# A change to a kernel

A Trainium2 kernel in raw Bass. Each change is traced through the code before it is run; then its result is given, and at the end why.

## The inputs

From the reference program:

~~~python
D_MODEL = 1024
BATCH = 1
SEQ = 1024
DEPTH = 1
CHUNK = 64
BLOCK_Q = 128
N_BRANCH = 4
HEAD_DIM = 64
BRANCH_HEADS = 4
BRANCH_WIDTH = BRANCH_HEADS * HEAD_DIM
LRU_WIDTH = BRANCH_WIDTH
LRU_BLOCKS = BRANCH_HEADS
LRU_BLOCK = LRU_WIDTH // LRU_BLOCKS
LRU_C = 8.0
CONV_W = 4
SB_HEADS = BRANCH_HEADS
SB_WIDTH = BRANCH_WIDTH
GDN_HEADS = BRANCH_HEADS
GDN_WIDTH = BRANCH_WIDTH
RW_HEADS = BRANCH_HEADS
RW_WIDTH = BRANCH_WIDTH
W_LORA = 32
A_LORA = 32
G_LORA = 64
RW_LN_EPS = 64e-5
FFN_DIM = 2816
FFN_CONV_W = 3
EPS = 1e-6
LRU_IN = (LRU_WIDTH, LRU_WIDTH)
SB_IN = (SB_WIDTH, SB_WIDTH, SB_WIDTH)
GDN_IN = (GDN_WIDTH, GDN_WIDTH, GDN_WIDTH, GDN_WIDTH, GDN_HEADS, GDN_HEADS)
RW_IN = (RW_WIDTH, RW_WIDTH, RW_WIDTH, W_LORA, A_LORA, G_LORA)
MIXER_IN = (sum(LRU_IN), sum(SB_IN), sum(GDN_IN), sum(RW_IN))
IN_DIM = sum(MIXER_IN)
kernel_name = "hybrid_gated_parallel_mixer_trunk"
~~~

The reference program's inputs, by name, type and shape:

~~~text
x: float32 [1, 1024, 1024]
c: float32 [1, 1024]
norm1_g: float32 [1, 1024]
norm2_g: float32 [1, 1024]
final_g: float32 [1024]
w_ada: float32 [1, 1024, 6144]
b_ada: float32 [1, 6144]
w_in: float32 [1, 1024, 3208]
lru_conv_w: float32 [1, 4, 256]
lru_conv_b: float32 [1, 256]
lru_w_r: float32 [1, 4, 64, 64]
lru_b_r: float32 [1, 256]
lru_w_i: float32 [1, 4, 64, 64]
lru_b_i: float32 [1, 256]
lru_lambda: float32 [1, 256]
gdn_conv_w: float32 [1, 4, 768]
gdn_a_log: float32 [1, 4]
gdn_dt_bias: float32 [1, 4]
gdn_norm_g: float32 [1, 64]
rw_mu: float32 [1, 896]
rw_w0: float32 [1, 256]
rw_w_up: float32 [1, 32, 256]
rw_a0: float32 [1, 256]
rw_a_up: float32 [1, 32, 256]
rw_g_up: float32 [1, 64, 256]
rw_k_k: float32 [1, 256]
rw_k_a: float32 [1, 256]
rw_r_k: float32 [1, 4, 64]
rw_ln_g: float32 [1, 256]
rw_ln_b: float32 [1, 256]
w_branch: float32 [1, 4, 256, 1024]
w_gate: float32 [1, 4, 1024, 1024]
b_gate: float32 [1, 4, 1024]
w_out: float32 [1, 1024, 1024]
ffn_w_gate: float32 [1, 1024, 2816]
ffn_w_up: float32 [1, 1024, 2816]
ffn_conv_w: float32 [1, 3, 2816]
ffn_w_down: float32 [1, 2816, 1024]
~~~

## The kernel

This version passes the check below. Parts that the changes do not touch are left out, as marked.

~~~python
from contextlib import ExitStack
import numpy as np
import concourse.bass as bass
from concourse import mybir
F32 = mybir.dt.float32
F32R = mybir.dt.float32r
ALU = mybir.AluOpType
ACT = mybir.ActivationFunctionType
P = 128
D = 1024
S = 1024
KT = D // P
HALF = 512
NB = S // P
EPS = 1e-6
RW_LN_EPS = 64e-5
HEAD = 64
CHUNK = 64
W_COLS = 10 * P
FFN = 2816
FT = FFN // P
GT = 4
NG = FT // GT
UG = 2 * GT + 4
U_MIX, U_BR, U_OUT, U_FFN = 26, 58, 62, 70
UNITS = U_FFN + 2 * FT + 4 * NG + 2
OUT_ORDER = [0, 1, 2, "gate", 3, 4, "up", 5, 6, 7]
OUT_POS = {m: U_OUT + p for p, m in enumerate(OUT_ORDER)}
FIRST_SLOT = {"gate": 2, "up": 3}
P_TILES, P_EARLY = 20, 16
RW_TILES, GDN_TILES, L_TILE = range(10, 16), range(16, 24), 24
P_ROW = {**{10 + n: n for n in range(6)}, **{16 + n: 10 + n for n in range(6)}, 22: 18, 23: 19}
LORA_ROW = [6, 7, 8, 9, 16, 17]
SB_STEPS = [(b, hd) for b in reversed(range(NB)) for hd in range(4)]
# ... lines 35 to 48 stand in the diff
                 + ["ws"] + _SUM + ["+rw_p2", "ws", "+gd_g1"] + _SUM + ["+gd_g2", "rw_m1", "gd_m", "rw_m2"]),
    "functions": (["rw_tokVA", "rw_tokBK", "rw_x", "gd_eg", "uw"]
                  + ["+rw_sq", "+rw_ex", "+rw_ex", "+rw_ex", "+rw_dec", "+gd_sq", "+gd_bb", "+rw_ln", "+rw_rn"]
                  + ["+gd_ln", "+gd_rn", "rw_y", "gd_y2", "+gd_dt", "gd_lno", "gd_rno", "rw_y2", "rw_lno", "rw_rno"]),
# ... lines 53 to 60 stand in the diff
for _group, _labels in EVENTS.items():
    ORDER[_group] = [(_l[1:], 0) for _l in _labels if _l[0] == "+"]
    for _i in range(NB):
        ORDER[_group] += [(_l[1:], _i + 1) if _l[0] == "+" else (_l, _i) for _l in _labels if _l[0] != "+" or _i < NB - 1]
PAR = {}
_n = 0
for _name, _w in (("n1", 8), ("n2", 8), ("nf", 8), ("b_ada", 48), ("lru_cw", 8), ("lru_cb", 2), ("lru_br", 2),
                  ("lru_bi", 2), ("lru_lam", 2), ("gdn_cw", 24), ("rw_mu", 7), ("rw_w0", 2), ("rw_a0", 2),
                  ("rw_kk", 2), ("rw_ka", 2), ("rw_rk", 2), ("rw_lng", 2), ("rw_lnb", 2), ("b_gate", 32),
                  ("ffn_cw", 66), ("gdn_ng", 1), ("alog", 4), ("dtb", 4)):
    PAR[_name] = slice(_n, _n + _w)
    _n += _w
NPAR = _n
MASKS = ["ident", "tri", "suffix", "bd", "past", "npast", "reset", "ones"]
M = {n: i for i, n in enumerate(MASKS)}
CHUNK_MASKS = ["tri", "strict", "nstrict", "neg", "lv1", "lv1T", "lv2", "lv4", "lv8", "lv16", "lv32", "ident"]
CM = {n: len(MASKS) * P + i * CHUNK for i, n in enumerate(CHUNK_MASKS)}
MSK_TILES = len(MASKS) + len(CHUNK_MASKS) * CHUNK // P
def mask_table():
    r = np.arange(P)[:, None]
    c = np.arange(P)[None, :]
    same = (r // CHUNK) == (c // CHUNK)
    t = {"ident": r == c, "tri": same & (c >= r), "strict": same & (c > r), "suffix": same & (r > c),
         "bd": (r // HEAD) == (c // HEAD), "ones": (r >= 0) & (c >= 0),
         "past": c < r, "npast": c >= r, "reset": (r >= 0) & (c % CHUNK != 0)}
    for s in (1, 2, 4, 8, 16, 32):
        t[f"lv{s}"] = (r // (2 * s) == c // (2 * s)) & (r % (2 * s) >= s) & (c % (2 * s) < s)
    t["lv1T"] = t["lv1"].T
    out = {k: v.astype(np.float32) for k, v in t.items()}
    out["nstrict"] = -out["strict"]
    out["neg"] = np.where(t["tri"], 0.0, -1e30).astype(np.float32)
    own = lambda m: np.where(r < CHUNK, m[:, :CHUNK], m[:, CHUNK:])
    return np.concatenate([out[n] for n in MASKS] + [own(out[n]) for n in CHUNK_MASKS], axis=1)
def program(nc, a, out):
    ctx = ExitStack()
    with ctx:
        def sb(name, shape, dt=F32):
            return ctx.enter_context(nc.sbuf_tensor(name, shape, dt))
        sems = {}
        group_of = {label.lstrip("+"): group for group, labels in EVENTS.items() for label in labels}
        emitted = {group: 0 for group in EVENTS}
        def sem(name):
            name = group_of.get(name, name)
            if name not in sems:
                sems[name] = ctx.enter_context(nc.semaphore(name))
            return sems[name]
        def done(label, i):
            group = group_of[label]
            assert (label, i) == ORDER[group][emitted[group]], (label, i, ORDER[group][emitted[group]])
            emitted[group] += 1
            return sem(label)
        def at(label, i, nth=None):
            places = [n for n, e in enumerate(ORDER[group_of[label]]) if e == (label, i)]
            return places[-1 if nth is None else nth - 1] + 1
# ... lines 115 to 128 left out
        state = sb("state", [P, 2, 2, P])
# ... lines 130 to 146 left out
        mbank = ctx.enter_context(nc.psum_tensor("mbank", [P, 4, HALF], F32))
        gb = [gbank[:, i, :] for i in range(4)]
        mb = [mbank[:, i, :] for i in range(4)]
# ... lines 150 to 177 left out
        rw = {}
        rw["r"], rw["k"], rw["v"], rw["sw"], rw["sa"] = (pblk[:, n * 256:(n + 1) * 256] for n in range(5))
        rw["gate"] = gz[:, 0:256]
        for n_ in ("gs", "gm", "ex0", "exn", "kkr", "t1", "rn"):
            rw[n_] = xroom(256)
        for n_, c_ in (("ex1", 256), ("ar", 1024), ("bm", 256), ("km", 256), ("bt", 256), ("kt", 256), ("tokVA", 512),
                       ("tokBK", 512), ("ltr", 256), ("akt", 256), ("rbt", 256), ("rkt", 256), ("T", 256), ("TT", 256),
                       ("Y", 256), ("x", 256), ("bon", 256), ("yc", 256), ("y2", 256)):
            rw[n_] = room("rw_" + n_, c_)
        rw["y"], rw["o"] = rw["x"], rw["yc"]
        xo[0] = 0
        gd = {}
        gd["acc"], gd["z"] = pblk[:, 1280:2048], gz[:, 256:512]
        for n_, c_ in (("sq", 512), ("rn", 512), ("kn", 256), ("kbq", 512), ("qd", 256), ("eg", 256), ("vb", 256), ("kbe", 256),
                       ("kd", 256), ("ltr", 256), ("qkt", 256), ("T", 256), ("TT", 256), ("Y", 256), ("dt", 256),
                       ("bb", 512), ("o", 256), ("y2", 256), ("rno", 256)):
            gd[n_] = room("gd_" + n_, c_)
        rw["bonp"] = rw["gs"]
        ars = [rw["ar"][:, 0:512], rw["ar"][:, 512:1024]]
        uw, u_all = room("uw", 512), room("u", 512)
        rw["u"], gd["u"] = u_all[:, 0:256], u_all[:, 256:512]
# ... lines 199 to 221 left out
        def _(sp):
# ... lines 223 to 252 left out
            for t in range(2):
                cols = slice(t * P, (t + 1) * P)
# ... lines 255 to 278 left out
            def block_out(i):
                sp.wait_ge(sem("gated"), i * 4 + 4)
# ... lines 281 to 300 left out
            sp.wait_ge(sem("gated"), 4 * NB)
# ... lines 302 to 332 left out
        def _(pool):
# ... lines 334 to 337 left out
            pool.memset(state[:], 0.0).then_inc(sem("zero_set"), 1)
            pool.wait_ge(sem("zero_set"), 5)
            def split(u, slot, landed, cols=KT * P, used=None, to=None):
# ... lines 341 to 348 left out
                pieces = [slice(n * w, (n + 1) * w) for n in range(4)]
# ... lines 350 to 407 left out
        def _(pe):
# ... lines 409 to 415 left out
            def gemm(bank, slot, hf, rhs_hi, rhs_lo, ks, first=0, last=None, off=0):
                last = 3 * ks if last is None else last
                for q in range(first, last):
                    k, which = divmod(q, 3)
                    w = (w_lo if which == 2 else w_hi)[:, slot, off + k * P:off + (k + 1) * P]
# ... lines 421 to 450 left out
            def in_job(j, first=0, last=None):
                u, hf = 10 + j // 2, j % 2
                if first == 0:
                    pe.wait_ge(sem("w_split"), u + 1)
                    pe.wait_ge(sem(f"gb{2 * hf}_read"), u)
                mm = gemm(2 * hf, u % 2, hf, h_hi, h_lo, KT, first, last)
# ... lines 457 to 514 left out
            def gates(i, upto):
                while at_mm[i] < upto:
                    if at_mm[i] < 120:
                        n, q = divmod(at_mm[i], 60)
                    else:
                        n, q = 2 + (at_mm[i] - 120) // 48, (at_mm[i] - 120) % 48
                    if q == 0:
                        pe.wait_ge(sem("w_split"), i * 4 + (U_MIX + 1 + n))
                    hf, q = divmod(q, 30 if n < 2 else 24)
                    job = 2 * n + hf
                    if q < 24:
                        if q == 0:
                            pe.wait_ge(sem(f"gb{2 * hf}_read"), i * 4 + (U_MIX + n))
                        step = min(upto - at_mm[i], 24 - q)
                        mm = gemm(2 * hf, n % 2, hf, h_hi, h_lo, KT, q, q + step)
                        if q + step == 24:
                            mm.then_inc(sem(f"gb{2 * hf}_full"), 1)
                    else:
                        if q == 24 and i * 4 + job == 0:
                            for nm, c_ in (("lru_hi", 2), ("lru_lo", 2), ("sb_hi", 8), ("sb_lo", 8)):
                                pe.wait_ge(sem(nm), c_)
                        elif q == 24:
                            pe.wait_ge(sem("gated"), i * 4 + job)
                        step = min(upto - at_mm[i], 30 - q)
                        mm = gemm(1, n, hf, ra[:, 4 * n:4 * n + 2], ra[:, 4 * n + 2:4 * n + 4], 2, q - 24,
                                  q - 24 + step, KT * P)
                        if q + step == 30:
                            mm.then_inc(sem("gb1_full"), 1)
                    at_mm[i] += step
            for n in range(len(SB_STEPS) + 1):
# ... lines 545 to 551 left out
                if 0 <= t < 4:
                    gates(0, FILL_TAIL[t])
# ... lines 554 to 570 left out
            gates(0, FILL_PRE[0])
# ... lines 572 to 574 left out
            gates(0, FILL_PRE[1])
# ... lines 576 to 582 left out
            def gd_sums(i):
                pe.wait_ge(sem("gd_bb"), at("gd_bb", i))
                pe.wait_ge(sem("gd_ln"), at("gd_ln", i))
                for h in range(4):
                    for c in (slice(0, 64), slice(64, 128)):
# ... lines 588 to 592 left out
            gates(0, FILL_PRE[2])
            gd_sums(0)
            for i in range(NB):
                ar_i = ars[i % 2]
                chunks = (slice(0, 64), slice(64, 128))
                def heads(bank, lhs, rhs, signal=None, off=0, first=None):
                    for h in range(4):
                        hc = slice(h * 64, h * 64 + 64)
                        for c in chunks:
                            mm = pe.matmul(mb[bank][c, off + h * 64:off + h * 64 + 64], lhs[c, hc],
                                           m_("ident")[c, c] if rhs is None else rhs[c, hc],
                                           start=True if first is None else first and h == 0, stop=True,
                                           skip_group_check=first is not None)
                    if signal:
                        mm.then_inc(done(signal, i), 1)
                def scores(b0, key, both, signal):
                    for h in range(4):
                        r, t = 64 * (h % 2), h // 2
                        for c in chunks:
                            out_ = mb[b0 + h % 2][c, 0:256].rearrange("p (w t n) -> p w t n", w=2, t=2)[:, :, t, :]
                            rhs = both[r:r + 64, t * 256:(t + 1) * 256].rearrange("p (w n) -> p w n", w=2)[:, :, c]
                            last = pe.matmul(out_, key[r:r + 64, t * P + c.start:t * P + c.stop], rhs, start=True, stop=True)
# ... lines 615 to 620 left out
                pe.wait_ge(sem("rw_ar"), at("rw_ar", i, 2))
                for t in range(2):
                    pe.transpose(mb[3][:, t * P:(t + 1) * P], rw["v"][:, t * P:(t + 1) * P], m_("ident"))
                for t in range(2):
                    last = pe.transpose(mb[3][:, (2 + t) * P:(3 + t) * P], ar_i[:, t * 256:t * 256 + P], m_("ident"))
# ... lines 626 to 630 left out
                pe.wait_ge(sem("rw_km"), at("rw_km", i))
                scores(0, rw["km"], ar_i, "rw_p6")
                pe.wait_ge(sem("rw_tl"), at("rw_tl", i))
# ... lines 634 to 636 left out
                gates(i, FILL_S1[0])
                pe.wait_ge(sem("rw_bm"), at("rw_bm", i))
                pe.wait_ge(sem("rw_tokBK"), at("rw_tokBK", i))
                scores(2, rw["bm"], ar_i, None)
                for h in range(4):
                    r, t = 64 * (h % 2), h // 2
                    for c, other in zip(chunks, chunks[::-1]):
                        last = pe.matmul(mb[2 + h % 2][other, 256 + t * 64:320 + t * 64], rw["bm"][r:r + 64, t * P + c.start:t * P + c.stop],
                                         ar_i[r:r + 64, t * 256 + c.start:t * 256 + c.stop], start=True, stop=True)
                last.then_inc(done("rw_p7", i), 1)
                pe.wait_ge(sem("rw_akt"), at("rw_akt", i, 2))
                for h in range(4):
                    r, t = 64 * (h % 2), h // 2
                    for c, other in zip(chunks, chunks[::-1]):
                        last = pe.matmul(mb[h % 2][other, t * 64:t * 64 + 64], ar_i[r:r + 64, t * 256 + c.start:t * 256 + c.stop],
                                         rw["bm"][r:r + 64, t * P + c.start:t * P + c.stop], start=True, stop=True)
                last.then_inc(done("rw_p8", i), 1)
                pe.wait_ge(sem("gd_dtm"), at("gd_dtm", i))
                pe.wait_ge(sem("rw_bonp"), at("rw_bonp", i))
                pe.matmul(gb[3][:, 0:256], m_("bd"), rw["bonp"], start=True, stop=True).then_inc(done("rw_p3", i), 1)
                gates(i, FILL_S1[1])
                pe.wait_ge(sem("rw_ltr"), at("rw_ltr", i, 3))
                heads(3, rw["akt"], rw["tokVA"], "rw_r1")
                pe.wait_ge(sem("rw_bon"), at("rw_bon", i))
                for t in range(4):
                    last = pe.matmul(gb[3][:, t * P:(t + 1) * P], gd["bb"][:, t * P:(t + 1) * P],
                                     m_("tri" if t < 2 else "ident"), start=True, stop=True)
                last.then_inc(done("gd_g3", i), 1)
                pe.wait_ge(sem("gd_kn"), at("gd_kn", i))
                pe.wait_ge(sem("rw_T"), at("rw_T", i, 1))
                for t in range(2):
                    pe.transpose(mb[1][:, t * P:(t + 1) * P], gd["kn"][:, t * P:(t + 1) * P], m_("ident"))
                for t in range(2):
                    last = pe.transpose(mb[1][:, (2 + t) * P:(3 + t) * P], gd["acc"][:, (4 + t) * P:(5 + t) * P], m_("ident"))
                last.then_inc(done("gd_g4", i), 1)
                gates(i, FILL_S1[2])
                pe.wait_ge(sem("rw_x"), at("rw_x", i))
                pe.wait_ge(sem("gd_kb"), at("gd_kb", i))
                scores(2, gd["kn"], gd["kbq"], "gd_g5")
# ... lines 676 to 681 stand in the diff
                    o_, r_ = bank[dst, hc], rhs[src, hc]
                    if s_:
                        o_, r_ = halves(o_, s_, upper), halves(r_, s_, upper)
                    return pe.matmul(o_, lhs[src, hc], r_, start=True, stop=True)
                for lv in range(5):
                    size = 2 << lv
                    wide = None if lv == 0 else size
                    pe.wait_ge(sem("gd_T"), at("gd_T", i, lv + 1))
                    for h in range(4):
                        inv_product(mb[3], gd["ltr"], gd["T"], h, c0, c0, wide)
                        inv_product(mb[0], rw["ltr"], rw["T"], h, c1, c0, wide)
                        inv_product(mb[0], rw["ltr"], rw["T"], h, c0, c1, wide)
                        mm = inv_product(mb[3], gd["ltr"], gd["T"], h, c1, c1, wide)
                    mm.then_inc(done("inv_Y", i), 1)
                    gates(i, FILL_INV[lv])
                    pe.wait_ge(sem("gd_Ym"), at("gd_Ym", i, lv + 1))
                    if lv:
                        pe.wait_ge(sem("gd_TT"), at("gd_TT", i, lv))
                    if lv < 4:
                        for h in range(4):
                            inv_product(gb[3], gd["TT"], gd["Y"], h, c0, c0, size)
                            inv_product(mb[1], rw["TT"], rw["Y"], h, c1, c0, size)
                            inv_product(mb[1], rw["TT"], rw["Y"], h, c0, c1, size)
                            mm = inv_product(gb[3], gd["TT"], gd["Y"], h, c1, c1, size)
                        mm.then_inc(done("inv_Z", i), 1)
                    for h in range(4):
                        for n_, b_ in enumerate((rw, gd)):
                            bank = mb[2][:, 256 * n_:256 * n_ + 256]
                            inv_product(bank, b_["Y"], b_["TT"], h, c0, c0, size, 1)
                            mm = inv_product(bank, b_["Y"], b_["TT"], h, c1, c1, size, 1)
                    mm.then_inc(done("inv_ZT", i), 1)
# ... lines 713 to 719 stand in the diff
                            last = pe.matmul(mb[bank][r:r + 64, o_:o_ + 64], key[c, h * 64:h * 64 + 64],
                                             b_["TT"][c, h * 64:h * 64 + 64], start=True, stop=True)
                last.then_inc(done("r3", i), 1)
                gates(i, FILL_STATE[0])
                def from_state(par_):
                    R = slice(64 * par_, 64 * par_ + 64)
                    if par_:
                        pe.wait_ge(sem("gd_S"), at("gd_S", i, 4))
                    elif i:
                        pe.wait_ge(sem("gd_S"), at("gd_S", i - 1))
                    else:
                        pe.wait_ge(sem("zero_set"), 5)
                    if par_ == 0:
# ... lines 733 to 772 stand in the diff
                to_state(0)
                if i < NB - 1:
                    key_norm(i + 1)
                gates(i, FILL_STATE[2])
                from_state(1)
                if i < NB - 1:
                    gd_norm(i + 1)
                gates(i, FILL_STATE[3])
                to_state(1)
                if i < NB - 1:
                    gd_sums(i + 1)
                gates(i, FILL_STATE[4])
                pe.wait_ge(sem("rw_y"), at("rw_y", i))
                pe.wait_ge(sem("gd_S"), at("gd_S", i, 8))
                pe.matmul(mb[0][:, 0:256], m_("bd"), rw["y"], start=True, stop=True).then_inc(done("rw_m1", i), 1)
                pe.wait_ge(sem("gd_y2"), at("gd_y2", i))
                pe.matmul(mb[1][:, 0:256], m_("bd"), gd["y2"], start=True, stop=True).then_inc(done("gd_m", i), 1)
                gates(i, FILL_STATE[5])
                pe.wait_ge(sem("rw_y2"), at("rw_y2", i))
                pe.matmul(mb[0][:, 256:512], m_("bd"), rw["y2"], start=True, stop=True).then_inc(done("rw_m2", i), 1)
                gates(i, FILL_STATE[6])
            pe.wait_ge(sem("gated"), 4 * NB)
            for hf in range(2):
                pe.wait_ge(sem(f"gb{2 * hf}_read"), U_BR)
            with pe.Fori(0, 2) as i:
                for n in range(2):
                    pe.wait_ge(sem("w_split"), i * 2 + (U_BR + 1 + n))
                    for q in range(4):
                        br, bank = q % 2, 2 * (q % 2)
                        pe.wait_ge(sem("gated"), i * 8 + (4 * NB - 1 + 4 * n + q))
                        pe.wait_ge(sem("o_lo"), 1 + br)
                        for hf in range(2):
                            mm = gemm(bank + hf, n, hf, ra[:, 4 * br:4 * br + 2], ra[:, 4 * br + 2:4 * br + 4], 2, off=q * 256)
                        mm.then_inc(sem("br_full"), 1)
            def out_unit(m, slot, first):
                pe.wait_ge(sem("w_split"), OUT_POS[m] + 1)
                for hf in range(2):
                    if first:
                        pe.wait_ge(sem("gated"), 6 * NB)
                    else:
                        pe.wait_ge(sem("x1"), m * 2 + hf - 3)
                    if first and slot == 0:
# ... lines 815 to 843 left out
            def first_tile():
                for hf in range(2):
                    pe.wait_ge(sem("x1"), 2 * KT - 1 + hf)
                    for k in range(KT):
# ... lines 848 to 850 left out
                        for up, s_ in enumerate(FIRST_SLOT.values()):
# ... lines 852 to 916 left out
        def _(act):
# ... lines 918 to 977 left out
            for c in range(2):
# ... lines 979 to 981 left out
                act.activation(fa[:, 13, :], mbank[:, 0:2, :].rearrange("p b s -> p (b s)"), ACT.Sigmoid,
                               bias=pc("lru_br", c)).then_inc(sem("lru_gates"), 1)
                act.activation(fa[:, 14, :], mbank[:, 2:4, :].rearrange("p b s -> p (b s)"), ACT.Sigmoid,
# ... lines 985 to 1000 left out
            def sb_sigmoids(n):
                b, hd = SB_STEPS[n]
                keys = (b + 1) * P
                z = mbank[:, 0:2, :].rearrange("p b s -> p (b s)")[:, 0:keys]
# ... lines 1005 to 1012 left out
            def sb_copy(n):
# ... lines 1014 to 1018 left out
                act.activation(fa[:, 14 + n % 2, 0:keys], mbank[:, 2:4, :].rearrange("p b s -> p (b s)")[:, 0:keys],
# ... lines 1020 to 1096 left out
            def prep_norms(i):
                act.activation(gd["sq"], gd["acc"][:, 0:512], ACT.Square).then_inc(done("gd_sq", i), 1)
                c = slice(4 * i, 4 * i + 4)
# ... lines 1100 to 1119 left out
            for i in range(NB):
                ahead = i < NB - 1
                def gate_sig(job):
                    n, hf = divmod(job, 2)
                    act.wait_ge(sem(f"gb{2 * hf}_full"), i * 4 + (U_MIX + 1 + n))
                    if i * 4 + job:
                        act.wait_ge(sem("gated"), i * 4 + job)
# ... lines 1127 to 1136 left out
                act.activation(rw["tokVA"], mb[3], ACT.Copy).then_inc(done("rw_tokVA", i), 1)
                act.wait_ge(sem("rw_p5"), at("rw_p5", i))
                act.activation(rw["tokBK"], mb[2], ACT.Copy).then_inc(done("rw_tokBK", i), 1)
# ... lines 1140 to 1148 left out
                act.activation(uw.rearrange("p (c n) -> p c n", c=2), mbank[:, 0::3, 0:256], ACT.Copy).then_inc(done("uw", i), 1)
# ... lines 1150 to 1156 left out
                act.wait_ge(sem("rw_Yd"), at("rw_Yd", i, 2))
                act.activation(rw["y"], mb[2][:, 0:256], ACT.Copy).then_inc(done("rw_y", i), 1)
                act.wait_ge(sem("gd_Yd"), at("gd_Yd", i, 2))
# ... lines 1160 to 1193 left out
            def last_square(hf):
                c = slice(hf * HALF, (hf + 1) * HALF)
# ... lines 1196 to 1209 left out
            for n in range(2 * KT):
                hf, k = divmod(n, KT)
                c = slice(hf * HALF, (hf + 1) * HALF)
# ... lines 1213 to 1263 left out
        def _(dve):
# ... lines 1265 to 1299 left out
            def softplus(nth, y, n, out_ap):
                st = sp_t[:, :, 0:n]
                done = sem("softplus_steps")
                dve.scalar_tensor_tensor(st[:, 1, :], y, -1.0, y, ALU.mult, ALU.max).then_inc(sem("softplus_abs"), 1)
                dve.wait_ge(sem("softplus_exp"), nth)
                dve.tensor_scalar(st[:, 3, :], st[:, 2, :], 1.0, None, ALU.add).then_inc(sem("softplus_1p"), 1)
                dve.wait_ge(sem("softplus_1p"), nth)
                dve.tensor_scalar(st[:, 5, :], st[:, 3, :], 1.0, None, ALU.subtract).then_inc(done, 1)
                dve.wait_ge(done, 8 * nth - 7)
                dve.tensor_scalar(st[:, 6, :], st[:, 5, :], 0.0, None, ALU.is_equal).then_inc(done, 1)
                dve.tensor_scalar(st[:, 7, :], st[:, 5, :], 1e-8, None, ALU.max).then_inc(done, 1)
                dve.wait_ge(done, 8 * nth - 5)
                dve.reciprocal(st[:, 5, :], st[:, 7, :]).then_inc(done, 1)
                dve.wait_ge(sem("softplus_ln"), nth)
                dve.wait_ge(done, 8 * nth - 4)
                dve.tensor_tensor(st[:, 5, :], st[:, 5, :], st[:, 4, :], ALU.mult).then_inc(done, 1)
                dve.wait_ge(done, 8 * nth - 3)
                dve.tensor_tensor(st[:, 5, :], st[:, 5, :], st[:, 6, :], ALU.add).then_inc(done, 1)
                dve.wait_ge(done, 8 * nth - 2)
                dve.tensor_tensor(st[:, 5, :], st[:, 5, :], st[:, 2, :], ALU.mult).then_inc(done, 1)
                dve.wait_ge(done, 8 * nth - 1)
                dve.scalar_tensor_tensor(out_ap, y, 0.0, st[:, 5, :], ALU.max, ALU.add).then_inc(done, 1)
# ... lines 1322 to 1360 left out
            for c in range(2):
                x_, u_ = fa[:, c, :], fa[:, 12, :]
# ... lines 1363 to 1365 left out
                dve.tensor_scalar(u_, x_, pc("lru_cw", c * 4 + 3), pc("lru_cb", c), ALU.mult, ALU.add).then_inc(chain, 1)
                n += 1
                for t in range(1, 4):
                    dve.wait_ge(chain, n)
                    ins = dve.scalar_tensor_tensor(u_[:, t:], x_[:, 0:S - t], pc("lru_cw", c * 4 + 3 - t), u_[:, t:],
# ... lines 1371 to 1378 left out
                dve.tensor_tensor(fa[:, 14, :], fa[:, 14, :], u_, ALU.mult).then_inc(chain, 1)
# ... lines 1380 to 1390 left out
                dve.tensor_tensor_scan(u_, fa[:, 15, :], fa[:, 14, :], 0.0, ALU.mult, ALU.add).then_inc(sem("lru_scan"), 1)
                dve.wait_ge(sem("lru_scan"), c + 1)
                dve.wait_ge(sem("lru_gelu"), c + 1)
                dve.tensor_tensor(u_, u_, fa[:, 2 + c, :], ALU.mult).then_inc(sem("lru_o"), 1)
                dve.wait_ge(sem("lru_hi"), c + 1)
                dve.tensor_tensor(ra[:, 2 + c, :], u_, ra[:, c, :].bitcast(F32), ALU.subtract).then_inc(sem("lru_lo"), 1)
# ... lines 1397 to 1451 left out
            st = {"n": 0, "seen": 0}
            def did(ins):
                ins.then_inc(ch, 1)
                st["n"] += 1
                return st["n"]
            def after(k):
                if k > st["seen"]:
                    dve.wait_ge(ch, k)
                    st["seen"] = k
# ... lines 1461 to 1464 left out
            both = lambda b0: mbank[:, b0:b0 + 2, 0:256].rearrange("p b (w t c) -> p b w t c", w=2, t=2)
# ... lines 1466 to 1469 left out
            def prep_keys(i):
                dve.wait_ge(sem("pblk_in"), i * 16 + 16)
                dve.tensor_tensor(t2(rw["kkr"]), t2(k_), over_t(PAR["rw_kk"].start, 2), ALU.mult).then_inc(done("rw_kkr", i), 1)
                for t in range(2):
                    c = slice(t * P, (t + 1) * P)
# ... lines 1475 to 1481 left out
            def prep_bonus(i):
# ... lines 1483 to 1486 left out
                dve.tensor_tensor(t2(rw["bonp"]), t2(rw["bonp"]), over_t(PAR["rw_rk"].start, 2), ALU.mult).then_inc(done("rw_bonp", i), 1)
            def prep_decayed(i):
# ... lines 1489 to 1491 left out
                dve.tensor_tensor(ar[:, :, 1, :], t2(r_), t2(rw["ex1"]), ALU.mult).then_inc(done("rw_ar", i), 1)
                after(kk)
                dve.scalar_tensor_tensor(ar[:, :, 0, :], t2(rw["kkr"]), -1.0, t2(rw["ex0"]), ALU.mult, ALU.mult).then_inc(done("rw_ar", i), 1)
                dve.tensor_tensor(rw["km"], rw["t1"], rw["exn"], ALU.mult).then_inc(done("rw_km", i), 1)
            def prep_tails(i):
# ... lines 1497 to 1499 left out
                dve.tensor_tensor(rw["bm"], rw["bm"], rw["exn"], ALU.mult).then_inc(done("rw_bm", i), 1)
                dve.wait_ge(sem("rw_km"), at("rw_km", i))
                dve.tensor_tensor(c4(rw["kt"]), c4(rw["km"]), ends, ALU.mult).then_inc(done("rw_tl", i), 1)
                dve.wait_ge(sem("rw_bm"), at("rw_bm", i))
                dve.tensor_tensor(c4(rw["bt"]), c4(rw["bm"]), ends, ALU.mult).then_inc(done("rw_tl", i), 1)
# ... lines 1505 to 1519 left out
            for i in range(NB):
                ahead = i < NB - 1
                def gated(job):
                    n, hf = divmod(job, 2)
                    dve.wait_ge(sem(f"gb{2 * hf}_read"), i * 4 + (U_MIX + 1 + n))
                    dve.wait_ge(sem("gb1_full"), i * 4 + job + 1)
                    m_half = mix[:, hf * HALF:(hf + 1) * HALF]
                    if n == 0:
                        if hf == 0 and i:
                            dve.wait_ge(sem("block_stored"), 48 * i)
                        dve.tensor_tensor(m_half, sig, gb[1], ALU.mult).then_inc(sem("gated"), 1)
                    else:
                        k = did(dve.tensor_tensor(sig, sig, gb[1], ALU.mult))
                        after(k)
                        dve.tensor_tensor(m_half, m_half, sig, ALU.add).then_inc(sem("gated"), 1)
                def first_blocks(nm, b_, turned, signal, add):
                    T, TT = b_["T"], b_["TT"]
                    if nm == "gd":
                        did(dve.tensor_tensor(t64(TT), t64(b_["ltr"]), over4("lv1T"), ALU.mult))
                    dve.wait_ge(sem(signal), at(signal, i))
                    if nm == "rw":
                        k1 = did(dve.tensor_tensor(eo(T), turned, eo_mask("lv1"), ALU.mult))
                    else:
                        k1 = did(dve.tensor_tensor(t64(T), turned, over4("lv1"), ALU.mult))
                    after(k1)
                    k2 = did(dve.tensor_tensor(t64(TT), over4("ident"), t64(TT), ALU.add if nm == "rw" else ALU.subtract))
                    after(k2)
                    dve.tensor_tensor(t64(T), over4("ident"), t64(T), add).then_inc(done(f"{nm}_T", i), 1)
                dve.wait_ge(sem("rw_p6"), at("rw_p6", i))
                dve.tensor_tensor(eo(rw["akt"]), both(0)[:, :, 0], eo_mask("strict"), ALU.mult).then_inc(done("rw_akt", i), 1)
                dve.tensor_tensor(eo(rw["rkt"]), both(0)[:, :, 1], eo_mask("tri"), ALU.mult).then_inc(done("rw_akt", i), 1)
                dve.wait_ge(sem("rw_p7"), at("rw_p7", i))
                dve.tensor_tensor(eo(rw["ltr"]), mbank[:, 2:4, 256:384].rearrange("p b (t c) -> p b t c", t=2), eo_mask("nstrict"),
                                  ALU.mult).then_inc(done("rw_ltr", i), 1)
                dve.tensor_tensor(eo(rw["TT"]), both(2)[:, :, 0], eo_mask("lv1T"), ALU.mult).then_inc(done("rw_ltr", i), 1)
                dve.tensor_tensor(eo(rw["rbt"]), both(2)[:, :, 1], eo_mask("tri"), ALU.mult).then_inc(done("rw_ltr", i), 1)
                dve.wait_ge(sem("rw_p3"), at("rw_p3", i))
                dve.tensor_tensor(rw["bon"], gb[3][:, 0:256], v_, ALU.mult).then_inc(done("rw_bon", i), 1)
                dve.wait_ge(sem("rw_ltr"), at("rw_ltr", i, 2))
                first_blocks("rw", rw, mbank[:, 0:2, 0:P].rearrange("p b (t c) -> p b t c", t=2), "rw_p8", ALU.add)
                dve.wait_ge(sem("gd_g3"), at("gd_g3", i))
                dve.wait_ge(sem("gd_eg"), at("gd_eg", i))
                dve.tensor_tensor(kbq[:, :, 0, :], t2(gd["kn"]), t2(gb[3][:, 256:512]), ALU.mult).then_inc(done("gd_kb", i), 1)
                did(dve.tensor_tensor(t2(gd["qd"]), kbq[:, :, 1, :], t2(gd["eg"]), ALU.mult))
                dve.wait_ge(sem("gd_g4"), at("gd_g4", i))
                dve.tensor_tensor(h64(gd["vb"]), h64(mb[1][:, 256:512]), per_head(i, 1, 64), ALU.mult).then_inc(done("gd_tok", i), 1)
                dve.tensor_tensor(h64(gd["kbe"]), h64(mb[1][:, 0:256]), per_head(i, 4, 64), ALU.mult).then_inc(done("gd_tok", i), 1)
                dve.tensor_tensor(h64(gd["kd"]), h64(mb[1][:, 0:256]), per_head(i, 3, 64), ALU.mult).then_inc(sem("pblk_read"), 1)
                dve.wait_ge(sem("gd_g5"), at("gd_g5", i))
                dve.wait_ge(sem("gd_dt"), at("gd_dt", i))
                k = did(dve.tensor_tensor(eo(gd["ltr"]), both(2)[:, :, 0], eo(gd["dt"]), ALU.mult))
# ... lines 1571 to 1579 stand in the diff
                    for nm, b_, bank in (("rw", rw, 0), ("gd", gd, 3)):
                        dve.tensor_tensor(t64(b_["Y"]), t64(mb[bank][:, 0:256]), over4(f"lv{size}"), ALU.mult).then_inc(done(f"{nm}_Ym", i), 1)
                    if lv == 1 or lv == 3:
                        gated((lv + 1) // 2)
                    if lv == 2 and ahead:
                        prep_keys(i + 1)
                    if lv == 4 and ahead:
                        prep_key_scale(i + 1)
                    if lv < 4:
                        dve.wait_ge(sem("inv_Z"), at("inv_Z", i, lv + 1))
                        for nm, b_, bank in (("rw", rw, mb[1]), ("gd", gd, gb[3])):
                            T = halves(b_["T"], size, 0)
                            dve.tensor_tensor(T, T, halves(bank[:, 0:256], size, 0), ALU.subtract).then_inc(done(f"{nm}_T", i), 1)
                    dve.wait_ge(sem("inv_ZT"), at("inv_ZT", i, lv + 1))
                    for nm, b_, off in (("rw", rw, 0), ("gd", gd, 256)):
                        TT = halves(b_["TT"], size, 1)
                        dve.tensor_tensor(TT, TT, halves(mb[2][:, off:off + 256], size, 1), ALU.subtract).then_inc(done(f"{nm}_TT", i), 1)
# ... lines 1597 to 1604 stand in the diff
                        for t in range(2):
                            for r in (0, 64):
                                e_ = t * P + 64 * par_ + 63
                                decay = rw_dec[r:r + 64, i % 2, 2 * t + par_:2 * t + par_ + 1] if nm == "rw" else gd["eg"][r:r + 64, e_:e_ + 1]
                                dve.scalar_tensor_tensor(state[r:r + 64, st_, t, r:r + 64], state[r:r + 64, st_, t, r:r + 64],
                                                         decay, s_bank[r:r + 64, t * P + r:t * P + r + 64], ALU.mult,
                                                         ALU.add).then_inc(done(f"{nm}_S", i), 1)
                gated(3)
                new_values(0)
                if ahead:
                    prep_bonus(i + 1)
                dve.wait_ge(sem("rw_dec"), at("rw_dec", i))
                next_state(0)
                if ahead:
                    prep_decayed(i + 1)
                new_values(1)
                if ahead:
                    prep_tails(i + 1)
                next_state(1)
                if ahead:
                    prep_gd(i + 1)
                dve.wait_ge(sem("rw_m1"), at("rw_m1", i))
                dve.scalar_tensor_tensor(rw["yc"], mb[0][:, 0:256], -1.0 / HEAD, rw["y"], ALU.mult, ALU.add).then_inc(done("rw_yc", i), 1)
                dve.wait_ge(sem("gd_rno"), at("gd_rno", i))
                k = did(dve.scalar_tensor_tensor(gd["o"], mb[3][:, 0:256], pc("gdn_ng"), gd["rno"], ALU.mult, ALU.mult))
                after(k)
                dve.wait_ge(sem("gz_in"), i * 16 + 16)
                dve.tensor_tensor(gd["o"], gd["o"], gd["z"], ALU.mult).then_inc(done("gd_o", i), 1)
                dve.wait_ge(sem("rw_rno"), at("rw_rno", i))
                k = did(dve.tensor_tensor(rw["yc"], rw["yc"], rw["u"], ALU.mult))
                after(k)
                for t in range(2):
                    c = slice(t * P, (t + 1) * P)
                    k = did(dve.tensor_scalar(rw["yc"][:, c], rw["yc"][:, c], pc("rw_lng", t), pc("rw_lnb", t), ALU.mult, ALU.add))
                after(k)
                k = did(dve.tensor_tensor(rw["yc"], rw["yc"], rw["bon"], ALU.add))
                after(k)
                dve.tensor_tensor(rw["o"], rw["yc"], rw["gate"], ALU.mult).then_inc(done("rw_o", i), 1)
            for n in range(2):
# ... lines 1644 to 1650 left out
            for m in range(KT):
                for n in range(2):
# ... lines 1653 to 1655 left out
                    dve.tensor_tensor(fa[:, 12 + s_, :], fa[:, 12 + s_, :],
                                      gbank[:, 2 * n:2 * n + 2, :].rearrange("p b s -> p (b s)"), ALU.mult).then_inc(sem("gated"), 1)
                    dve.wait_ge(sem(f"mix_in{m // 4}"), 16)
                    dve.wait_ge(sem("gated"), 4 * NB + t + 1)
# ... lines 1660 to 1670 left out
            def x1_half(m, hf):
                dve.wait_ge(sem("half_done"), 2 * m + hf + 1)
                c = slice(hf * HALF, (hf + 1) * HALF)
# ... lines 1674 to 1683 left out
            def add_last_squares(hf):
                c = slice(hf * HALF, (hf + 1) * HALF)
# ... lines 1686 to 1688 left out
            def h2_norm(n):
                hf, k = divmod(n, KT)
                c = slice(hf * HALF, (hf + 1) * HALF)
# ... lines 1692 to 1695 left out
            def h2_lo(n):
                hf, k = divmod(n, KT)
                c = slice(hf * HALF, (hf + 1) * HALF)
# ... lines 1699 to 1714 left out
            def ffn_dve(t, s_, up_half, cw):
# ... lines 1716 to 1722 left out
                for hf in range(2):
                    c = slice(hf * HALF, (hf + 1) * HALF)
# ... lines 1725 to 1729 left out
            def down_add(m, bank, count):
                dve.wait_ge(sem("half_done"), count)
                dve.scalar_tensor_tensor(fa[:, m, :], mbank[:, bank:bank + 2, :].rearrange("p b s -> p (b s)"),
# ... lines 1733 to 1750 left out
            def fin_add(m, hf):
                c = slice(hf * HALF, (hf + 1) * HALF)
# ... lines 1753 to 1755 left out
            def fin_norm(k, hf):
                c = slice(hf * HALF, (hf + 1) * HALF)
# ... lines 1758 to 1783 left out
    lru, sbw, gdn, rw = w[:, :512], w[:, 512:1280], w[:, 1280:2312], w[:, 2312:]
# ... lines 1785 to 1832 left out
~~~

## The check

Each version is built for the chip and then run in the instruction-level simulator with its race detector on. The run must end, and the outputs must be finite and agree with the reference within bounds. A version can fail by a data race, a semaphore race, a deadlock, NaN or inf, wrong values, a read of memory that it has not written, or a refusal by the build. The simulator fills memory that was never written with NaN and refuses most reads of bytes that still belong to an earlier tile.

## Change 1, to the kernel above

~~~diff
--- before.py
+++ after.py
@@ -35,14 +35,14 @@
 JOBS_AHEAD = 8
 LRU_JOBS = [range(0, 2), range(2, 5), range(5, JOBS_AHEAD)]
 FILL_TAIL, FILL_PRE = (6, 12, 18, 24), (30, 44, 50)
-FILL_S1 = (10, 22, 38, 50)
+FILL_S1 = (10, 22, 38, 43, 50)
 FILL_INV = (64, 78, 92, 106, 116)
 FILL_LAST = 122
 FILL_STATE = (130, 140, 152, 168, 184, 200, 216)
 E_HALF = float(np.exp(-0.5))
 _INV_P = ["inv_Y", "inv_Z", "inv_ZT"]
 _INV_T = ["rw_Ym", "gd_Ym", "rw_T", "gd_T", "rw_TT", "gd_TT"]
-_SUM = ["rw_s", "rw_Yd", "gd_s", "gd_Yd"]
+_SUM = ["rw_s", "gd_s", "rw_Yd", "gd_Yd"]
 EVENTS = {
     "products": (["rw_p4", "rw_p6", "rw_p5", "rw_p7", "rw_p8", "rw_p3", "rw_r1", "gd_g3", "gd_g4", "gd_g5", "gd_g6"]
                  + _INV_P * 4 + ["inv_Y", "inv_ZT", "r3"]
@@ -53,8 +53,8 @@
     "values": (["rw_akt", "rw_akt", "rw_ltr", "rw_ltr", "rw_ltr", "rw_bon", "rw_T", "gd_kb", "gd_tok", "gd_tok", "gd_ltr", "gd_qkt", "gd_T"]
                + _INV_T * 2 + _INV_T[:2] + ["+rw_kkr", "+rw_gs", "+rw_gs"] + _INV_T[2:] + _INV_T
                + ["rw_Ym", "gd_Ym", "+rw_gm", "+rw_k2", "rw_TT", "gd_TT"]
-               + ["rw_u", "gd_u", "+rw_bonp"] + ["rw_S"] * 4 + ["gd_S"] * 4
-               + ["+rw_ar", "+rw_ar", "+rw_km", "rw_u", "gd_u", "+rw_bm", "+rw_tl", "+rw_tl"] + ["rw_S"] * 4 + ["gd_S"] * 4
+               + ["new_u", "+rw_bonp"] + ["rw_S"] * 4 + ["gd_S"] * 4
+               + ["+rw_ar", "+rw_ar", "+rw_km", "new_u", "+rw_bm", "+rw_tl", "+rw_tl"] + ["rw_S"] * 4 + ["gd_S"] * 4
                + ["+gd_kn", "+gd_kq", "+gd_dtm", "rw_yc", "gd_o", "rw_o"]),
 }
 ORDER = {}
@@ -676,6 +676,7 @@
                 gates(i, FILL_S1[3])
                 pe.wait_ge(sem("gd_ltr"), at("gd_ltr", i))
                 heads(1, gd["ltr"], None, "gd_g6")
+                gates(i, FILL_S1[4])
                 c0, c1 = chunks
                 def inv_product(bank, lhs, rhs, h, src, dst, s_=None, upper=0):
                     hc = slice(h * 64, h * 64 + 64)
@@ -713,7 +714,11 @@
                 gates(i, FILL_LAST)
                 for nm, off, b_, rhs, key in (("rw", 0, rw, rw["x"], rw["tokVA"][:, 256:512]), ("gd", 256, gd, gd["vb"], gd["kbe"])):
                     pe.wait_ge(sem(f"{nm}_TT"), at(f"{nm}_TT", i, 5))
-                    heads(1, b_["TT"], rhs, off=off, first=nm == "rw")
+                    for h in range(4):
+                        u_ = 256 + off // 2 + h // 2 * 64
+                        for c in chunks:
+                            pe.matmul(mb[1 + h % 2][c, u_:u_ + 64], b_["TT"][c, h * 64:h * 64 + 64], rhs[c, h * 64:h * 64 + 64],
+                                      start=nm == "rw" and h < 2, stop=True, skip_group_check=True)
                     for h in range(4):
                         r, o_ = 64 * (h % 2), off // 2 + h // 2 * 64
                         for c, bank in zip(chunks, (0, 3)):
@@ -733,40 +738,41 @@
                         pe.wait_ge(sem("uw"), at("uw", i))
                     for st in range(2):
                         for t in range(2):
-                            w_ = par_ * 256 + st * P + t * 64
-                            last = pe.matmul(mb[1][R, st * 256 + t * P:st * 256 + (t + 1) * P], uw[:, w_:w_ + 64],
-                                             state[:, st, t, :], start=False, stop=True, skip_group_check=True)
+                            w_, u_ = par_ * 256 + st * P + t * 64, 256 + st * P + t * 64
+                            for e, r in enumerate((0, 64)):
+                                last = pe.matmul(mb[1 + e][R, u_:u_ + 64], uw[r:r + 64, w_:w_ + 64], state[r:r + 64, st, t, r:r + 64],
+                                                 start=False, stop=True, skip_group_check=True)
                     last.then_inc(done("ws", i), 1)
                 def to_state(par_):
                     R = slice(64 * par_, 64 * par_ + 64)
-                    for nm, b_, st, yb, s_bank in (("rw", rw, 0, 2, mb[0]), ("gd", gd, 1, 3, gb[1])):
+                    def from_queries(nm, st, yb):
                         for t in range(2):
-                            q_ = (ar_i[:, t * 256 + P + 64 * par_:t * 256 + P + 64 * par_ + 64] if nm == "rw"
-                                  else gd["qd"][:, t * P + 64 * par_:t * P + 64 * par_ + 64])
-                            pe.matmul(mb[yb][:, t * P + 64 * par_:t * P + 64 * par_ + 64], state[:, st, t, :], q_,
-                                      start=(par_ == 0 and t == 0), stop=True, skip_group_check=True)
-                        pe.wait_ge(sem(f"{nm}_u"), at(f"{nm}_u", i, par_ + 1))
+                            y_ = slice(t * P + 64 * par_, t * P + 64 * par_ + 64)
+                            for r in (0, 64):
+                                q_ = ar_i[r:r + 64, t * 256 + P + 64 * par_:t * 256 + P + 64 * par_ + 64] if nm == "rw" else gd["qd"][r:r + 64, y_]
+                                pe.matmul(mb[yb][r:r + 64, y_], state[r:r + 64, st, t, r:r + 64], q_,
+                                          start=nm == "gd" and par_ == 0 and t == 0, stop=True, skip_group_check=True)
+                    from_queries("gd", 1, 3)
+                    pe.wait_ge(sem("new_u"), at("new_u", i, par_ + 1))
+                    from_queries("rw", 0, 2)
+                    for nm, terms, s_bank in (("rw", ((rw["tokBK"][R, 0:256], rw["u"]), (rw["tokBK"][R, 256:512], rw["tokVA"])), mb[0]),
+                                              ("gd", ((gd["kd"][R, :], gd["u"]),), gb[1])):
                         if nm == "gd" and par_ == 0:
                             pe.wait_ge(sem("gated"), i * 4 + 4)
                         for t in range(2):
-                            c = slice(t * P, (t + 1) * P)
-                            if nm == "rw":
-                                pe.matmul(s_bank[:, c], rw["tokBK"][R, c], rw["u"][R, c],
-                                          start=True, stop=False)
-                                last = pe.matmul(s_bank[:, c], rw["tokBK"][R, 256 + t * P:256 + (t + 1) * P], rw["tokVA"][R, c],
-                                                 start=False, stop=True)
-                            else:
-                                last = pe.matmul(s_bank[:, c], gd["kd"][R, c], gd["u"][R, c], start=True, stop=True)
+                            for n_, (key, val) in enumerate(terms):
+                                for r in (0, 64):
+                                    hc = slice(t * P + r, t * P + r + 64)
+                                    last = pe.matmul(s_bank[r:r + 64, hc], key[:, hc], val[R, hc], start=n_ == 0,
+                                                     stop=n_ == len(terms) - 1)
                         last.then_inc(done(f"{nm}_s", i), 1)
-                        terms = [(b_["u"], rw["rbt"] if nm == "rw" else gd["qkt"])]
-                        if nm == "rw":
-                            terms.append((rw["tokVA"], rw["rkt"]))
-                        for h in range(4):
-                            r, c = 64 * (h % 2), (h // 2) * P + 64 * par_
+                    for nm, terms, yb in (("rw", ((rw["u"], rw["rbt"]), (rw["tokVA"], rw["rkt"])), 2), ("gd", ((gd["u"], gd["qkt"]),), 3)):
+                        for t in range(2):
                             for lhs, rhs in terms:
-                                last = pe.matmul(mb[yb][r:r + 64, c:c + 64], lhs[R, h * 64:h * 64 + 64],
-                                                 rhs[R, h * 64:h * 64 + 64], start=False, stop=True,
-                                                 skip_group_check=True)
+                                for r in (0, 64):
+                                    hc, c = slice(t * P + r, t * P + r + 64), t * P + 64 * par_
+                                    last = pe.matmul(mb[yb][r:r + 64, c:c + 64], lhs[R, hc], rhs[R, hc], start=False, stop=True,
+                                                     skip_group_check=True)
                         last.then_inc(done(f"{nm}_Yd", i), 1)
                 from_state(0)
                 gates(i, FILL_STATE[1])
@@ -1571,9 +1577,9 @@
                 after(k)
                 dve.tensor_tensor(t64(gd["ltr"]), t64(gd["ltr"]), over4("strict"), ALU.mult).then_inc(done("gd_ltr", i), 1)
                 dve.tensor_tensor(eo(gd["qkt"]), both(2)[:, :, 1], eo(gd["dt"]), ALU.mult).then_inc(done("gd_qkt", i), 1)
-                gated(0)
                 dve.wait_ge(sem("gd_qkt"), at("gd_qkt", i))
                 first_blocks("gd", gd, t64(mb[1][:, 0:256]), "gd_g6", ALU.subtract)
+                gated(0)
                 for lv in range(5):
                     size = 2 << lv
                     dve.wait_ge(sem("inv_Y"), at("inv_Y", i, lv + 1))
@@ -1597,8 +1603,8 @@
                 def new_values(par_):
                     R = slice(64 * par_, 64 * par_ + 64)
                     dve.wait_ge(sem("ws"), at("ws", i, par_ + 1))
-                    for nm, off in (("rw", 0), ("gd", 256)):
-                        dve.tensor_copy(u_all[R, off:off + 256], mb[1][R, off:off + 256]).then_inc(done(f"{nm}_u", i), 1)
+                    dve.tensor_copy(u_all[R, :].rearrange("p (q e c) -> p e q c", e=2, c=64),
+                                    mbank[R, 1:3, 256:512].rearrange("p e (q c) -> p e q c", c=64)).then_inc(done("new_u", i), 1)
                 def next_state(par_):
                     for nm, st_, s_bank in (("rw", 0, mb[0]), ("gd", 1, gb[1])):
                         dve.wait_ge(sem(f"{nm}_s"), at(f"{nm}_s", i, par_ + 1))
~~~

### Trace

1. The hunks, in order.
- `FILL_S1` gains 43 as a fourth entry. `_SUM` becomes rw_s, gd_s, rw_Yd, gd_Yd.
- In "values", each pair rw_u, gd_u becomes one `new_u`.
- PE runs `gates(i, FILL_S1[4])` after gd_g6.
- The product `TT`·rhs moves from bank 1 columns 0:512 to banks 1 and 2, columns 256:512.
- `from_state` and `to_state` use 64×64 head blocks. The state sums of both branches now precede the outputs.
- On DVE, `gated(0)` moves behind `first_blocks("gd")`.
- `new_values` becomes one copy from banks 1 and 2.

2. Does the fill split deadlock against the moved `gated(0)`? FILL_S1 reaches 38, then 43, and 50 after gd_g6. In `gates`, job 0 ends at count 30, so its gb1_full increment precedes. Counts 38 to 50 are hf 1, q 8 to 19, with no wait. Job 1 reaches q == 24 at count 54, inside `FILL_INV[0]` = 64, where PE waits for `gated` of 4i+1. By then PE has issued gd_g6 and the level-0 inv_Y. DVE needs only gd_g6 for `first_blocks`, then runs `gated(0)`, whose `gb1_full` of 4i+1 was met at count 30. PE's wait can be met. The ACT sigmoid lines are partly left out, but its printed wait for job 0 is an earlier `gated` value. No cycle shows.

3. Do the `done` assertions still hold? `to_state` emits rw_s, gd_s, rw_Yd, gd_Yd, which matches `_SUM`. `new_values` emits one `new_u` where the list has one, before rw_bonp in the first half and between rw_km and rw_bm in the second. `at("new_u", i, par_ + 1)` finds two places per block. The `ws` increment still precedes. The order agrees.

4. Flags of the new product. For rw, h = 0 has start in bank 1 on both chunks, and h = 1 has start in bank 2 on both chunks, so all four quadrants of both banks get clear bits. For h = 2 and 3, columns 320:384 have clear bits and are overwritten. The gd products at columns 384:512 do likewise. `from_state` then adds on set bits: w_ selects uw of (st, t), and u_ = 256 + st·128 + t·64 matches `256 + off // 2 + h // 2 * 64` with h = 2t + e. Values are right.

5. The copy of `new_values`: u_all has 8 blocks of 64, q = 0..3 and e = 0..1, so block 2q + e is head order. The source is bank 1 + e, column 256 + 64q. q = 0, 1 is rw and q = 2, 3 is gd. The shapes are [64, 2, 4, 64] on both sides. The output is fp32 SBUF with one PSUM input, which is legal.

6. Who used bank 2 before the moved product? At each level PE writes `bank = mb[2][:, 256 * n_:256 * n_ + 256]`, rw in columns 0:256 and gd in 256:512, and signals inv_ZT. DVE answers with `dve.tensor_tensor(TT, TT, halves(mb[2][:, off:off + 256], size, 1), ALU.subtract).then_inc(done(f"{nm}_TT", i), 1)`, rw first and then gd. At lv = 4, size is 32, so the gd read takes the upper half of each 64-column head within columns 256:512 of bank 2. Is that read complete before PE writes bank 2 again?

7. PE's next lines are `gates(i, FILL_LAST)`, then for rw `pe.wait_ge(sem(f"{nm}_TT"), at(f"{nm}_TT", i, 5))`, then the new matmuls. "values" is one semaphore and `at` gives the place of the fifth rw_TT. The list ends this part with "rw_TT", "gd_TT", so gd_TT is exactly one higher. The wait for rw is met with the gd subtract unfinished. PE then issues h = 0 into bank 1 and h = 1 into `mb[1 + 1]` at columns 256:320, partitions 0:64 and 64:128, with start. DVE may be reading columns 288:320 of the same partitions. The gd wait stands only in the second trip of the `nm` loop, after all eight rw matmuls. h = 3 hits columns 320:384, also under gd's read.

8. Does something else order the two? FILL_LAST goes from 116 to 122. That finishes job 3, then waits at count 120 for w_split and `gb0_read` of 4i + U_MIX + 2. The gb banks are read for the sigmoids on ACT, whose printed wait there concerns earlier `gated` counts, and the DVE jobs concerned are `gated(1)` and `gated(2)`, called at lv 1 and 3. None follows gd_TT of lv 4. The inv_Z and inv_ZT waits run the other way, PE to DVE. In the old code the rw product went to bank 1 only, whose last reader, the rw_T subtract of level 3, precedes rw_TT, so the rw wait was enough. Under the new layout nothing closes it. Both the bytes and the bank × quadrant collide, and the Trainium skill's PSUM page says that a TensorE write beside a VectorE read on one bank × quadrant raises a collision without arbitration.

9. The places behind it. `from_queries("rw")` writes bank 2 columns 0:256 without start. Those bits were cleared by the h = 1 start and not set since, so par 0 overwrites. It comes after `new_u`, so DVE's copy of bank 2 is over. `from_queries("gd")` goes to bank 3 after the wait for `uw`, the ACT copy that read banks 0 and 3. In par 1, `from_state(1)` writes banks 1 and 2 in partitions 64:128, after the par 0 copy was waited for.

10. State sums: for each t, both r blocks start in different quadrants, then the second rw term adds in the same columns before the next t starts. Finished columns lose only their bits. DVE reads only the diagonal blocks, and all of those are written. The `gated` wait for gb[1] stays before the gd sum. These close.

11. Weighing: the layout, event order and fill placement hold. One fault remains, in block 0 already. PE's rw product writes bank 2 columns 256:384 while only rw_TT, and not gd_TT, has been awaited. DVE's subtraction for gd reads that half. The race detector is expected to report this unordered PSUM access. Wrong values would be a later consequence.

Verdict before the run: it fails with a data race (chance of passing: 4 in 100).

### Result

The version failed with a data race.

~~~text
PsumBankConflict: PSUM bank conflict (core 0): PE WRITE(mbank) and the earlier DVE READ(mbank) both use PSUM bank 6, partitions 0-31, and nothing orders them: the earlier instruction is DVE instruction #432 and engine PE is only synchronized with DVE instructions through #431.
Prior Instruction I-12249 : DVE TensorTensor out=[dt.float32@fa_set+16416:[[20480, 128], [64, 4], [1, 32]]] in=[dt.float32@fa_set+16416:[[20480, 128], [64, 4], [1, 32]], dt.float32@mbank_set+1312:[[2048, 128], [64, 4], [1, 32]]] op=AluOpType.subtract  update:S[values]++1
Current Instruction I-3211 :  PE Matmult out=[dt.float32@mbank_set+1280:[[2048, 64], [1, 64]]] in=[dt.float32@fa_set+11584:[[20480, 64], [1, 64]], dt.float32@fa_set+11072:[[20480, 64], [1, 64]]] start_tensor_calc=True stop_tensor_calc=True tile_size=(64, 64) tile_position=(0, 0) 
~~~

## Trying a fix

Step 7 found it: DVE #432 is the gd `TT` subtract reading `mbank_set+1312`; PE's `mbank_set+1280` write is rw's h = 1. The rw wait covers only #431. Both branches' products need `gd_TT` awaited first; one hoisted wait also covers `rw_TT`.

~~~diff
--- before.py
+++ after.py
@@ -713,6 +713,6 @@
                     mm.then_inc(done("inv_ZT", i), 1)
                 gates(i, FILL_LAST)
+                pe.wait_ge(sem("gd_TT"), at("gd_TT", i, 5))
                 for nm, off, b_, rhs, key in (("rw", 0, rw, rw["x"], rw["tokVA"][:, 256:512]), ("gd", 256, gd, gd["vb"], gd["kbe"])):
-                    pe.wait_ge(sem(f"{nm}_TT"), at(f"{nm}_TT", i, 5))
                     for h in range(4):
                         u_ = 256 + off // 2 + h // 2 * 64
~~~

The fifth `gd_TT` follows the fifth `rw_TT` on the same semaphore and DVE reaches it after `inv_ZT`, which PE has already signalled, so both reads end before the product and no cycle arises. Event counts and space stay the same. The accumulation flags and the later readers of banks 1 and 2 hold on the printed lines. What remains is a second fault in the left-out bodies of `key_norm` or `gd_norm`, whose banks are not printed. Chance of passing: 88 in 100.

The patched version failed with a data race.

~~~text
PsumBankConflict: PSUM bank conflict (core 0): PE WRITE(mbank) and the earlier PE WRITE(mbank) both use PSUM bank 6, partitions 64-95, and nothing orders them: the earlier instruction is PE instruction #2141 and engine PE is only synchronized with PE instructions through #2123. PSUM collision: two Tensor Engine matmuls from different row tiles (stationary operands at SBUF partitions 64 and 0, tiling mode 64x64) write the same PSUM bank quadrant (partitions 64-127 and 64-127) without ordering. The PE array runs different row tiles of one tiling mode concurrently; on trn2 this is NRT error 1004 (PSUM_COLLISION) at 4 or more fp32 columns per matmul and silently wrong sums at 1-2 columns. Order the two with a semaphore wait, or put them on different banks. (neuron-cc's scheduler fences such pairs, in a pass concourse does not run; Tile serializes the accesses to each PSUM bank.)
[cut]
~~~

### A second try, on top of the first

The first fault is gone; a second that it hid now shows. The cut message leaves out both operand lists. If #2123 is the last matmul of `from_state(0)`, ten of `gates(i, FILL_STATE[1])` (130 to 140), four gd queries and four rw queries reach #2141: `from_queries("rw")`, t = 1, r = 64, row tile 64. The current write then fits the rw output sum for r = 64, whose `lhs[R, hc]` starts at partition 0. The change's 64×64 query blocks created this pair; bank 3 has the gd pair, and the second half mirrors both at r = 0. With `_SUM` reordered, `gd_S` no longer covers the first half's output sums, so `from_state(1)` in bank 2 and the next gd queries in bank 3 have the same slip. Waits on `rw_s` and `gd_Yd` order all of them and keep the layout.

~~~diff
--- before.py
+++ after.py
@@ -731,4 +731,5 @@
                     if par_:
                         pe.wait_ge(sem("gd_S"), at("gd_S", i, 4))
+                        pe.wait_ge(sem("gd_Yd"), at("gd_Yd", i, 1))
                     elif i:
                         pe.wait_ge(sem("gd_S"), at("gd_S", i - 1))
@@ -767,4 +768,5 @@
                                                      stop=n_ == len(terms) - 1)
                         last.then_inc(done(f"{nm}_s", i), 1)
+                    pe.wait_ge(sem("rw_s"), at("rw_s", i, par_ + 1))
                     for nm, terms, yb in (("rw", ((rw["u"], rw["rbt"]), (rw["tokVA"], rw["rkt"])), 2), ("gd", ((gd["u"], gd["qkt"]),), 3)):
                         for t in range(2):
~~~

Every query matmul precedes `rw_s`, and matmuls complete in order, so that wait covers banks 2 and 3 before either output sum. The `gd_Yd` wait covers the first half's sums before `from_state(1)`. Both increments are already issued by PE when it waits, so no deadlock arises, and no event count changes. State sums change row tile only after `gd_S`. The remaining risk is a row-tile pair or a bank use in left-out lines. Chance of passing: 86 in 100.

The patched version passed the check.

The pass confirms the three waits together. They cure both faults and keep the new layout, but no run tested the `gd_Yd` wait or the bank 3 pairs alone, and the version was not run on a chip. The message gives bank, partitions and row tiles; the pair of instructions is inferred from the second try's count, which the printed loops bear out. The second try's "With `_SUM` reordered, `gd_S` no longer covers the first half's output sums" holds for the rw sums only: in the old order gd_Yd already came after gd_s, so `gd_S` never covered the gd sums, and bank 3 needs the wait because the gd queries became 64-row tiles. The first forecast's "What remains is a second fault in the left-out bodies" is false: it lay in the printed `to_state`.

## Why change 1 failed

The rule behind the first fault is in the Trainium skill's PSUM page: two engines on one bank × quadrant must be ordered. Before change 1 the rw product stayed in bank 1, and that bank assignment protected it. The page reports a hardware error and wrong data for a TensorE write beside a VectorE read, so a run on the chip can give both whenever the two overlap (not run).

The second fault has its own rule, on the same page: two TensorE writes from different row tiles of one tiling mode must not access one bank × quadrant at the same time. Issue order alone does not keep them apart. The row tile follows the start partition of the stationary operand. In a query that is the head's r, in an output sum the half's `R`, and both write partitions from r. They differ at r = 64 in the first half and r = 0 in the second. Before change 1 the queries took all 128 rows of `state[:, st, t, :]`, so they were not 64-row tiles.

The trace in hindsight. The forecast of a data race was right. Step 7 decided it, with step 6 giving the read.

Step 7's "all eight rw matmuls" counts the rw product alone. The same trip also holds eight matmuls for r3, from the second `for h in range(4)` over `zip(chunks, (0, 3))`, before the gd wait.

Step 11's "One fault remains" is false. Step 9 follows bits and readers through the queries, but not the row tiles of PE's own writes, and the run of the first patch showed a race there. Step 9's remark on par 1 names only DVE's copy, while the first half's rw output sums had also written bank 2, partitions 64:128.

Step 11's "in block 0 already" is derived from the code; the message prints no block number. Step 2 rests partly on left-out ACT lines. The patched version passes with the fill split, the moved `gated(0)`, the flags and the single copy unchanged, so no fault in them shows in that check.

To carry over. When a change moves a matmul's output to another PSUM bank, find the last access of every other engine to the new bank × quadrant, read or write, and check that something before the first write, such as a wait that counts its increment, orders the two. On a semaphore shared by two branches, the wait for the first branch says nothing about increments of the second that come later in the order. When a change cuts matmuls into row tiles, also compare the row tiles of PE's own writes to each bank × quadrant. Where two of one tiling mode differ and no wait orders them already, add a wait or use different banks.
